# A change to a kernel

A Trainium2 kernel in raw Bass. Each change is traced through the code before it is run; then its result is given, and at the end why.

## The inputs

From the reference program:

~~~python
D_MODEL = 1024
BATCH = 1
SEQ = 128
DEPTH = 2
DEC_BATCH = 1
DEC_SEQ = 512
PAST_LEN = 128
GRID_W = 64
Q_BLOCK = 128
EPS = 1e-6
ROPE_THETA = 10000.0
N_MLA = (DEPTH + 1) // 2
N_GQA = DEPTH // 2
MLA_HEADS = 16
MLA_NOPE = 64
MLA_ROPE = 32
MLA_V = 64
Q_LORA = 384
KV_LORA = 256
KV_DIM = KV_LORA + MLA_ROPE
MLA_SCALE = 1.0 / math.sqrt(MLA_NOPE + MLA_ROPE)
GQA_HEADS = 16
GQA_KV_HEADS = 4
GQA_GROUP = GQA_HEADS // GQA_KV_HEADS
GQA_HEAD_DIM = 64
GQA_SCALE = 1.0 / math.sqrt(GQA_HEAD_DIM)
N_GROUPS = 4
EXPERTS_PER_GROUP = 4
N_EXPERTS = N_GROUPS * EXPERTS_PER_GROUP
TOP_K = 2
EXPERT_FF = 256
kernel_name = "hybrid_mla_gqa_hmoe_diffusion_step"
_drawn_inputs = setup_inputs
def setup_inputs(seed: int = 0) -> dict:
    key = jax.random.key(seed)
    ks = iter(jax.random.split(key, 40))
    f32 = jnp.float32
    D = D_MODEL
    def nrm(shape, scale):
        return scale * jax.random.normal(next(ks), shape, f32)
    def gain(shape):
        return 1.0 + 0.05 * jax.random.normal(next(ks), shape, f32)
    return {
        "x_prompt": nrm((BATCH, SEQ, D), 1.0),
        "x_sample": nrm((DEC_BATCH, DEC_SEQ, D), 1.0),
        "cache_mla": nrm((DEC_BATCH, N_MLA, PAST_LEN, KV_DIM), 1.0),
        "cache_gqa": nrm((DEC_BATCH, N_GQA, PAST_LEN, 2, GQA_KV_HEADS, GQA_HEAD_DIM), 1.0),
        "c": nrm((DEC_BATCH, D), 1.0),
        "c_ctx": nrm((D,), 1.0),
        "ada_w": nrm((DEPTH, D, 6 * D), 0.5 * D ** -0.5),
        "ada_b": nrm((DEPTH, 6 * D), 0.01),
        "norm_mix": gain((DEPTH, D)),
        "norm_ffn": gain((DEPTH, D)),
        "mla_w_dq": nrm((N_MLA, D, Q_LORA), D ** -0.5),
        "mla_q_norm": gain((N_MLA, Q_LORA)),
        "mla_w_uq": nrm((N_MLA, Q_LORA, MLA_HEADS * (MLA_NOPE + MLA_ROPE)), Q_LORA ** -0.5),
        "mla_w_dkv": nrm((N_MLA, D, KV_DIM), D ** -0.5),
        "mla_kv_norm": gain((N_MLA, KV_LORA)),
        "mla_w_uk": nrm((N_MLA, KV_LORA, MLA_HEADS, MLA_NOPE), KV_LORA ** -0.5),
        "mla_w_uv": nrm((N_MLA, KV_LORA, MLA_HEADS, MLA_V), KV_LORA ** -0.5),
        "mla_w_o": nrm((N_MLA, MLA_HEADS * MLA_V, D), (MLA_HEADS * MLA_V) ** -0.5),
        "gqa_w_qkv": nrm((N_GQA, D, (GQA_HEADS + 2 * GQA_KV_HEADS) * GQA_HEAD_DIM), D ** -0.5),
        "gqa_q_norm": gain((N_GQA, GQA_HEAD_DIM)),
        "gqa_k_norm": gain((N_GQA, GQA_HEAD_DIM)),
        "gqa_w_o": nrm((N_GQA, GQA_HEADS * GQA_HEAD_DIM, D), (GQA_HEADS * GQA_HEAD_DIM) ** -0.5),
        "moe_w_group": nrm((DEPTH, D, N_GROUPS), D ** -0.5),
        "moe_b_group": nrm((DEPTH, N_GROUPS), 0.01),
        "moe_w_expert": nrm((DEPTH, D, N_EXPERTS), D ** -0.5),
        "moe_b_expert": nrm((DEPTH, N_EXPERTS), 0.01),
        "moe_w_gate": nrm((DEPTH, N_EXPERTS, D, EXPERT_FF), D ** -0.5),
        "moe_w_up": nrm((DEPTH, N_EXPERTS, D, EXPERT_FF), D ** -0.5),
        "moe_w_down": nrm((DEPTH, N_EXPERTS, EXPERT_FF, D), EXPERT_FF ** -0.5),
        "final_norm": gain((D,)),
    }
def setup_inputs(seed=0):
    import zlib
    import numpy as np
    out = dict(_drawn_inputs(seed))
    spreads = {}
    factors = {'cache_mla': 4.451,
     'cache_gqa': 5.08,
     'ada_b': 3.662,
     'mla_q_norm': 8.0,
     'gqa_q_norm': 8.0,
     'moe_b_group': 5.744,
     'moe_b_expert': 8.0}
    for name, (base, spread) in spreads.items():
        noise = np.random.default_rng([zlib.crc32(name.encode()), seed]).standard_normal(out[name].shape)
        drawn = base * np.exp(spread * noise) if base else spread * noise
        out[name] = __import__('jax').numpy.asarray(drawn.astype(out[name].dtype))
    for name, factor in factors.items():
        out[name] = (out[name] * factor).astype(out[name].dtype)
    return out
~~~

## The kernel

This version passes the check below. Parts that the changes do not touch are left out, as marked.

~~~python
from contextlib import ExitStack
import numpy as np
import concourse.bass as bass
from concourse import mybir
F32 = mybir.dt.float32
I32 = mybir.dt.int32
ALU = mybir.AluOpType
ACT = mybir.ActivationFunctionType
AX = mybir.AxisListType
ds = bass.ds
P = 128
D = 1024
KD = D // P
NTILE = 5
LAT = NTILE - 1
# ... lines 16 to 21 left out
NOPE, ROPE, VD = 64, 32, 64
QD = NOPE + ROPE
QL, KVL = 384, 256
KV = KVL + ROPE
KVH, HD = 4, 64
NG, EPG = 4, 4
NE = NG * EPG
NR = NG + NE
# ... lines 30 to 32 left out
SLOT_TILES = (PAIRS - NE) // P + NE
OVER = SLOT_TILES - NE
# ... lines 35 to 46 left out
HALF_OUT, CTX_OUT = (13, 18), 11
# ... lines 48 to 55 stand in the diff
MAKE_AT = (0, 1, 3, 6, 7, 8)
ADA_AT = (2, 9)
PROMPT_AT = 4
NQ, NK = HEADS * HD, KVH * HD
SCALE = (QD ** -0.5, HD ** -0.5)
# ... lines 61 to 67 stand in the diff
C_CQ = C_SG + LAT * HD
# ... lines 69 to 76 left out
C_DUM = C_TO + OVER
# ... lines 78 to 85 stand in the diff
    return ap.unsqueeze(2).broadcast_to([ap.shape[0], ap.shape[1], n])
def split(ap, a):
    return ap.rearrange("p (a b) -> p a b", a=a)
XB = 32
XQ = P // XB
# ... lines 91 to 101 left out
RWC = 32
def program(nc, ctx, A, O):
# ... lines 104 to 108 left out
    def S(name, layer=None):
        key = name if layer is None else f"{name}_{layer}"
        if key not in sems:
            sems[key] = ctx.enter_context(nc.semaphore(key))
        return sems[key]
    const = sb("const", C_END)
    X = sb("X", NTILE * D)
    colb = sb("colb", VB_END)
    cond = sb("cond", 2 * KD)
    modc = sb("modc", 2 * MODC)
    modt = sb("modt", P)
    mod_vec = sb("mod_vec", 2 * P + 1)
    qkn_row = sb("qkn_row", 2 * HD)
    rbias, rw = sb("rbias", 2 * NR), sb("rw", KD * RWC)
    ssq_half = sb("ssq_half", 1)
    ssq, rstd, st = sb("ssq", NTILE), sb("rstd", NTILE), sb("st", 2 * NTILE)
    hst, hsum, hinv = sb("hst", HEADS), sb("hsum", HEADS), sb("hinv", HEADS)
    pst = sb("pst", 3 * (HEADS + KVH))
    arena = sb("arena", ARENA)
    expert, first_row, slot_i = sb("expert", SLOT_TILES, I32), sb("first_row", SLOT_TILES, I32), sb("slot_i", 2 * NTILE, I32)
    rounds = sb("rounds", 2, I32)
    ps = ctx.enter_context(nc.psum_tensor("ps", [P, 8 * BANK], F32))
    slots = nc.dram_tensor("slot_rows", (ROWS, D), F32).ap()
    modraw = [nc.dram_tensor(f"mod_raw{l}", (ADA_G, 2, 6 * D), F32).ap() for l in range(2)]
    modrow = [nc.dram_tensor(f"mod_rows{l}", (2, 6, D), F32).ap() for l in range(2)]
    ident, ones, tri = const[:, C_ID:C_ID + P], const[:, C_ONE:C_ONE + P], const[:, C_TRI:C_TRI + P]
    def bank(b, n=BANK, at=0):
        return ps[:, b * BANK + at:b * BANK + at + n]
    def ring(at, n):
        return arena[:, at:at + n]
    def ar(at, n):
        return arena[:, RING + at:RING + at + n]
# ... lines 141 to 147 stand in the diff
    m_key, m_ql, m_rope, kvn_row = ar(17280, NKEYT * KV), ar(25216, 2 * QL), ar(25984, 2 * ROPE), ar(9216, KVL)
    x_junk, m_junk = ar(13312, D), ar(5376, QL + KVL)
    m_V, m_kT, m_qT = ar(0, NKEYT * D), ar(6144, 4 * KEYS), ar(9216, 4 * TOK)
    m_ckvT, m_qlT = ar(11776, 2 * KEYS), ar(13312, 3 * TOK)
    g_qT, g_V, g_kT = ar(0, HEADS * TOK), ar(10240, NKEYT * NK), ar(15872, KVH * G_KEYS)
    g_qk, g_a, g_b, g_cache = ar(17664, 2 * (NQ + NK)), ar(20224, NQ + NK), ar(21504, NQ + NK), ar(14848, NK)
    xn = [lambda t, o=o: ar(o + (t % 2) * D, D) for o in (21120, 23040)]
# ... lines 155 to 160 left out
    mod_raw = (ar(26624, AW), ar(26624 + AW, AW))
    modg, zeros = ar(27392, ADA_G * P), ar(25216, D)
    vecb = modg[:, 0:P]
    e_h, e_hT, e_junk, e_r, e_row = ar(0, NTILE * D), ar(6144, 2 * D), ar(8192, D), ar(9216, 1024), ar(11776, 4 * D)
    e_LT, e_first = ar(10816, P), ar(10944, TOK)
    gate_m, norm_row = ar(11776, 2 * D), ar(13824, D)
# ... lines 167 to 184 left out
        half, at = divmod(it - 1, 2)
# ... lines 186 to 191 left out
        at = (s % 2) * 2 * BANK
# ... lines 193 to 204 left out
    def oT_block(l, m, it, n=1):
# ... lines 206 to 222 stand in the diff
    def item(name):
# ... lines 224 to 237 left out
    def slot_of(name, cols):
        s = place[name][0]
        return ring(s * SLOT, cols)
    def wait_landed(pe, name, more=0, less=0):
# ... lines 242 to 258 stand in the diff
        def load(sem, dst, src, cols, off=0):
            kk = src.shape[0] // P
            w = split(dst[:, 0:kk * cols], kk)
            src = src.rearrange("(k p) n -> p k n", p=P)
            ha = (kk + 1) // 2
# ... lines 264 to 272 stand in the diff
            for m, name in enumerate(("moe_w_gate", "moe_w_up")):
                src = A[name][l][ds(e, 1)].rearrange("e (p k) n -> p (e k n)", p=P)
                sp.dma_start(w[:, m], src).then_inc(S(f"ring_landed{s}"), 16)
        def load_dn(l, t, e):
            s = place[("dn", l, t)][0]
            w = split(ring(s * SLOT, 2 * D), 2)
            src = A["moe_w_down"][l][ds(e, 1)].rearrange("e (k p) n -> p (e k) n", p=P)
            for k in range(2):
                sp.dma_start(w[:, k:k + 1], src[:, k:k + 1]).then_inc(S(f"ring_landed{s}"), 16)
        def load_rows(l, t, u, used=None):
# ... lines 283 to 285 left out
            for q in range(XQ):
                dst = split(e_xs[q * XB:(q + 1) * XB, (u % 2) * D:(u % 2 + 1) * D], P // XB)
                src = slots[ds(row, P), q * (D // XQ):(q + 1) * (D // XQ)].rearrange("(r b) c -> b r c", b=XB)
                sp.dma_start(dst, src).then_inc(S(f"xs_landed{u % 2}", l), 16)
        def expert_of(t):
            return sp.value_load(expert[0:1, ds(t, 1)], min_val=0, max_val=NE - 1)
        def experts(l):
            load_gu(l, 0, 0)
            if l:
                sp.wait_ge(S("pv_done"), wide_done(PAIR - 1, HALF[1]))
            load_gu(l, 1, 1)
# ... lines 297 to 303 stand in the diff
            load_dn(l, 1, 1)
            load_rows(l, 3, 1, 2)
            R = rounds_needed(sp, l)
            def turn(t, u, before=None):
                e, e_next = expert_of(t), expert_of(t + 1)
                sp.wait_ge(S("gu_done", l), t)
# ... lines 310 to 330 left out
        def after_slot(s, n, R):
            kind, l, t = order[n - NSLOT]
            sp.wait_ge(S("gu_done" if kind == "gu" else "y_done", l), R * 2 + (t - LOOPED + 1))
            sp.nop().then_inc(S("slots_used"), 1)
            with sp.Fori(0, ROUNDS) as i:
                with sp.If(i >= R):
                    sp.nop().then_inc(S(f"ring_landed{s}"), 32)
        for j in range(ADA_START):
# ... lines 339 to 360 stand in the diff
            if b == 1:
                sp.wait_ge(S("gathered0"), 32)
# ... lines 363 to 369 stand in the diff
        for t in range(NTILE):
            sp.wait_ge(S("y_ready"), t + 1)
            dst = O[0][0] if t == 0 else O[1][0, (t - 1) * P:t * P, :]
            sp.dma_start(dst, y_rows[:, t * D:(t + 1) * D]).then_inc(S("results_stored"), 16)
        sp.wait_ge(S("results_stored"), 16 * NTILE)
# ... lines 375 to 380 stand in the diff
        for a in range(0, ROWS, KD * P):
            b = min(a + KD * P, ROWS)
            n = (b - a) // P
            pool.dma_start(slots[a:b, :].rearrange("(p r) n -> p r n", r=n), bmid(zeros, n)).then_inc(S("table_zeroed"), 16)
        pool.wait_ge(S("table_zeroed"), 16 * ZEROINGS)
        for l in range(2):
            for t in range(NTILE):
                pool.wait_ge(S("slotted"), NTILE * l + t + 1)
# ... lines 389 to 396 stand in the diff
                    pool.wait_ge(S("combined", l), t - 3)
# ... lines 398 to 402 left out
    @block.scalar
# ... lines 404 to 409 stand in the diff
        act.activation(cond[:], colb[:, VB_COND:VB_COND + 2 * KD], ACT.Silu).then_inc(S("cond_ready"), 1)
        def square(t, junk):
            act.activation(junk, xt(t), ACT.Square, accum_out=ssq[:, t:t + 1]).then_inc(S("squared"), 1)
            act.drain()
        def root(name, a, b, batch=0):
            n = STATS[name][1] + batch + 1
            act.wait_ge(S("mean"), n)
# ... lines 417 to 435 stand in the diff
            k = b - a
            for v in range(2):
                act.dma_start(split(modg[v * k:(v + 1) * k], ADA_G),
                              modraw[l][:, v, a * P:b * P].rearrange("g (k p) -> k g p", p=P)).then_inc(S("mod_landed"), 16)
# ... lines 440 to 446 stand in the diff
                    .then_inc(S("mod_stored"), 16)
        def rows_in(dst, l, c, v, sem):
            act.dma_start(dst, modrow[l][v, c:c + 1, :].broadcast_to([P, D])).then_inc(sem, 16)
# ... lines 450 to 480 left out
        def hook(l, m, r):
# ... lines 482 to 490 left out
            if (m, r) == (7, 6):
                act.wait_ge(S("mod_stored"), 32 * (l + 1))
# ... lines 493 to 504 stand in the diff
                    act.wait_ge(S("logits_part"), NTILE * l + t - 1)
# ... lines 506 to 514 left out
            def parts_out(t):
                act.wait_ge(S("logits_part"), NTILE * l + t + 1)
# ... lines 517 to 523 stand in the diff
                if 2 <= t:
# ... lines 525 to 530 left out
                if t == LAT:
# ... lines 532 to 534 left out
                    act.activation(e_junk[:, BANK:D], xt(LAT)[:, BANK:D], ACT.Square, accum_out=ssq[:, LAT:NTILE]).then_inc(S("squared"), 1)
# ... lines 536 to 546 stand in the diff
            def sil(t, u):
                act.wait_ge(S("gu_done", l), t + 1)
                act.activation(e_sil[:, (u % 2) * FF:(u % 2 + 1) * FF], bank(2 + u % 2, FF), ACT.Silu).then_inc(S("sil_ready", l), 1)
            def y_out(t, u, r, last=False):
# ... lines 551 to 556 left out
                row = act.value_load(first_row[0:1, ds(t, 1)], min_val=0, max_val=SPARE_ROW)
# ... lines 558 to 564 stand in the diff
# ... lines 565 to 571 left out
            for k in range(SLOT_TILES - LOOPED):
                if k + 1 < SLOT_TILES - LOOPED:
# ... lines 574 to 589 stand in the diff
# ... lines 590 to 594 left out
            for at in (NOPE, QD):
                last = act.activation(split(m_kT[at:at + ROPE], 4)[:, :, j * P:(j + 1) * P], bmid(bank(5, P, 2 * P)[0:ROPE], 4), ACT.Copy)
# ... lines 597 to 603 stand in the diff
# ... lines 604 to 606 left out
            if t == 0:
                act.wait_ge(S("proj_out", 0), 1)
                act.dma_start(O[2][0, 0], m_key[:, 5 * KV:6 * KV]).then_inc(S("state_stored", 0), 16)
# ... lines 610 to 638 left out
        def turned_g(t):
# ... lines 640 to 646 left out
            for half, at, n, start in g_keys_of(j):
                last = act.activation(split(g_kT[half * HD:(half + 1) * HD, :], KVH)[:, :, at:at + n],
                                      split(bank(7)[0:HD, :], KVH)[:, :, start:start + n], ACT.Copy)
# ... lines 650 to 656 stand in the diff
# ... lines 657 to 683 left out
    def _(dve):
        def settle():
            dve.drain()
        nc.vector.memset(ps[:, 5 * BANK:8 * BANK], 0.0).then_inc(S("parts_cleared"), 1)
# ... lines 688 to 697 stand in the diff
            settle()
            nc.vector.tensor_tensor(m, m, mod_vec[0:rows, 0:P], ALU.add)
            settle()
# ... lines 701 to 709 stand in the diff
            nc.vector.tensor_scalar(st[:, a:b], ssq[:, a:b], 1.0 / D, EPS, ALU.mult, ALU.add).then_inc(S("mean"), 1)
            dve.wait_ge(S("root"), first + batch + 1)
            nc.vector.reciprocal(rstd[:, a:b], st[:, NTILE + a:NTILE + b])
# ... lines 713 to 730 stand in the diff
        def residual(l, it):
# ... lines 732 to 737 left out
            nc.vector.tensor_tensor(xt(it), xt(it), mix, ALU.add).then_inc(S("mix_out"), 1)
# ... lines 739 to 781 left out
        def hook(l, m, r):
# ... lines 783 to 794 left out
            if l and m:
                if r == CTX_OUT - PER_PAIR:
                    prompt_out(l, m - 1)
                for half in range(2):
                    if r == HALF_OUT[half] - PER_PAIR:
# ... lines 800 to 808 stand in the diff
# ... lines 809 to 829 left out
        def post_g(t):
# ... lines 831 to 856 left out
            settle()
# ... lines 858 to 871 stand in the diff
# ... lines 872 to 902 left out
        def pick(l, t):
            lg, o, m = rt(T_LG, NR), rt(T_O, NR), rt(T_M, G5)
            dve.wait_ge(S("logits"), NTILE * l + t + 1)
            op(nc.vector.tensor_tensor(lg, bank(2, NR, P), rbias[:, l * NR:(l + 1) * NR], ALU.add)).then_inc(S("logits_in"), 1)
            first_max(o, lg, m, rt(T_MX, G5), rt(T_SC, NR), G5)
            op(nc.vector.scalar_tensor_tensor(rt(T_E2, NE), o[:, 0:NE], MASKED, lg[:, 0:NE], ALU.mult, ALU.add))
            first_max(rt(T_O2, NE), rt(T_E2, NE), rt(T_M2, NG), rt(T_MX2, NG), rt(T_SC, NE), NG)
            og, m12 = o[:, NE:NR], rt(T_M12, 2 * NE)
            nc.vector.tensor_tensor(split(m12[:, 0:NE], NG), split(o[:, 0:NE], NG), blast(og, EPG), ALU.mult)
            op(nc.vector.tensor_tensor(split(m12[:, NE:], NG), split(rt(T_O2, NE), NG), blast(og, EPG), ALU.mult))
            M = rt(R_M + t * NE, NE)
            op(nc.vector.tensor_tensor(M, m12[:, 0:NE], m12[:, NE:], ALU.add)).then_inc(S("picked"), 1)
            if t == 0:
                nc.vector.tensor_copy(rt(R_BEF + NE, NE), M)
            elif t + 1 < NTILE:
                nc.vector.tensor_tensor(rt(R_BEF + (t + 1) * NE, NE), rt(R_BEF + t * NE, NE), M, ALU.add)
            d = rt(T_D, NG)
            nc.vector.tensor_scalar(rt(R_SH + t * NG, NG), lg[:, NE:NR], m[:, NG:G5], None, ALU.subtract)
            op(nc.vector.tensor_tensor(d, rt(T_M2, NG), m[:, 0:NG], ALU.subtract))
            op(nc.vector.tensor_tensor(d, d, og, ALU.mult))
            last = nc.vector.tensor_reduce(rt(R_SH + NTILE * NG + t, 1), d, AX.X, ALU.add)
            settle()
            return last
# ... lines 926 to 936 left out
        def routing(l):
# ... lines 938 to 950 left out
            src = nt
            for k, dst in ((1, cs), (2, c2), (4, cs), (8, c2)):
                nc.vector.tensor_copy(dst[:, 0:k], src[:, 0:k])
                op(nc.vector.tensor_tensor(dst[:, k:NE], src[:, k:NE], src[:, 0:NE - k], ALU.add))
                src = dst
# ... lines 956 to 971 left out
            nc.vector.tensor_copy(first_row[:, 0:NE], const[:, C_EB:C_EB + NE])
            nc.vector.tensor_copy(first_row[:, NE:], row)
# ... lines 974 to 990 stand in the diff
                if t >= 2:
                    pick(l, t - 2)
# ... lines 993 to 1019 left out
            for half in range(2):
                c = slice(half * BANK, (half + 1) * BANK)
                nc.vector.scalar_tensor_tensor(h[:, c], h[:, c], rstd[:, LAT:NTILE], e_row[:, 3 * D:4 * D][:, c],
                                               ALU.mult, ALU.add).then_inc(S("h_ready") if half else S("half_h"), 1)
# ... lines 1024 to 1030 stand in the diff
            def xsT(t, u, r=0):
# ... lines 1032 to 1057 left out
            for k in range(SLOT_TILES - LOOPED):
# ... lines 1059 to 1061 left out
                if k + 1 < SLOT_TILES - LOOPED:
# ... lines 1063 to 1069 stand in the diff
            nc.vector.scalar_tensor_tensor(a, b, w_pair[:, NTILE + t:NTILE + t + 1], a, ALU.mult, ALU.add)
            settle()
            nc.vector.tensor_tensor(a, a, gate_m[:, v * D:(v + 1) * D], ALU.mult)
            settle()
            nc.vector.tensor_tensor(xt(t), xt(t), a, ALU.add).then_inc(S("combined", l), 1)
# ... lines 1075 to 1100 left out
    def _(pe):
        mm = nc.tensor.matmul
        def turn(out, in_, rows=P):
            return nc.tensor.transpose(out, in_, ident[0:rows, 0:rows])
        pe.wait_ge(S("first_inputs"), 16 * len(first_inputs))
        turn(bank(4, VB_END), vecb[0:VB_END], VB_END).then_inc(S("cols_turned"), 1)
# ... lines 1107 to 1113 stand in the diff
                for g in range(ADA_G):
                    k = ADA_G * r + g
# ... lines 1116 to 1132 stand in the diff
                if t == 0:
                    pe.wait_ge(*landed)
# ... lines 1135 to 1141 stand in the diff
                pe.wait_ge(S("oT_latent"), PAIR + l * 2 * PAIR)
# ... lines 1143 to 1154 left out
        def spare_free(l, m, r):
# ... lines 1156 to 1162 stand in the diff
            g = l * STEPS
# ... lines 1164 to 1209 left out
            for s in range(STEPS + 8 if l else STEPS + 4):
# ... lines 1211 to 1227 left out
                elif s >= 4:
# ... lines 1229 to 1236 stand in the diff
                pe.wait_ge(S("proj_out", 0), t + 1)
# ... lines 1238 to 1243 left out
            turn(ps[0:ROPE, 5 * BANK + 2 * P:5 * BANK + 3 * P], key[:, KVL:KV]).then_inc(S("turned", 0), 1)
        def turn_keys_g(t):
# ... lines 1246 to 1255 left out
            for h in range(KVH):
# ... lines 1257 to 1265 stand in the diff
                    turn_tile(l, t + 1)
# ... lines 1267 to 1329 left out
        def experts(l):
# ... lines 1331 to 1365 left out
            def feed_first(t, half):
                if t == 0 and half == 0:
                    pe.wait_ge(S("mix_out"), NTILE * l + LAT)
# ... lines 1369 to 1375 left out
            for t in range(NTILE):
# ... lines 1377 to 1383 stand in the diff
# ... lines 1384 to 1460 left out
        heads(1, score_g, lambda h, j: g_V[:, j * NK + (h // 4) * HD:j * NK + (h // 4 + 1) * HD], hook)
        experts(1)
# ... lines 1463 to 1468 stand in the diff
    row, col = (t // GRID_W).astype(np.float32), (t % GRID_W).astype(np.float32)
    for dim, at_c, at_s in ((ROPE, C_CM, C_SM), (HD, C_CG, C_SG)):
# ... lines 1471 to 1473 left out
        for f, at in ((np.cos, at_c), (np.sin, at_s)):
# ... lines 1475 to 1495 left out
def kernel(**inputs):
# ... lines 1497 to 1500 left out
    lay = {n: x for n, x in a.items() if n not in small}
    one, no = np.ones((KD, P), np.float32), np.zeros((KD, 1), np.float32)
    rows = []
    for l in range(2):
        gain = {1: a["norm_mix"][l].reshape(KD, P), 4: a["norm_ffn"][l].reshape(KD, P)}
        for v in range(2):
            for c in range(6):
# ... lines 1508 to 1514 stand in the diff
    lay["mla_w_uk"] = a["mla_w_uk"].reshape(KVL, HEADS * NOPE)
# ... lines 1516 to 1518 left out
    A = {n: nc.dram_tensor(f"in_{n}", x.shape, mybir.dt.from_np(x.dtype), kind="ExternalInput").ap() for n, x in lay.items()}
    shapes = ((1, P, D), (1, LAT * P, D), (1, 1, P, KV), (1, 1, P, 2, KVH, HD))
    O = [nc.dram_tensor(f"out_{i}", s, F32, kind="ExternalOutput").ap() for i, s in enumerate(shapes)]
# ... lines 1522 to 1525 left out
~~~

## The check

Each version is built for the chip and then run in the instruction-level simulator with its race detector on. The run must end, and the outputs must be finite and agree with the reference within bounds. A version can fail by a data race, a semaphore race, a deadlock, NaN or inf, wrong values, a read of memory that it has not written, or a refusal by the build. The simulator fills memory that was never written with NaN and refuses most reads of bytes that still belong to an earlier tile.

## Change 1, to the kernel above

~~~diff
--- before.py
+++ after.py
@@ -48,8 +48,13 @@
 ADA_G = 4
 ADA_Q = P // ADA_G
 AW = 384
-ADA_N = 6 * D // AW
 ADA_START = 6
+ADA_ITEMS = [(0, a, min(AW, 2 * D - a)) for a in range(0, 2 * D, AW)] + [(0, a, min(AW, 6 * D - a)) for a in range(2 * D, 6 * D, AW)]
+ADA_0 = len(ADA_ITEMS)
+ADA_ITEMS += [(1, a, AW) for a in range(0, 6 * D, AW)]
+ADA_ALL = len(ADA_ITEMS)
+ADA_PART = {(0, 1): ADA_0, (1, 0): ADA_0 + 6, (1, 1): ADA_ALL}
+ADA_FROM = (ADA_START, 7, 9, 11, 14, ADA_0)
 PART_ROWS = ((0, 2 * KD), (2 * KD, 6 * KD))
 KCH, QCH = KEYS // 2, TOK // 2
 MAKES = ("k", "k", "q", "q", "q", "q")
@@ -61,7 +66,8 @@
 ROUNDS = (SLOT_TILES - 2) // 2
 LOOPED = 2 * ROUNDS
 MASKED = -3.0e38
-C_ID, C_ONE, C_TRI, C_CM = 0, P, 2 * P, 3 * P
+C_ID, C_PS, C_ONE = 0, P, P + 4
+C_TRI, C_CM = C_ONE + P, C_ONE + 2 * P
 C_SM = C_CM + LAT * ROPE
 C_CG = C_SM + LAT * ROPE
 C_SG = C_CG + LAT * HD
@@ -78,8 +84,8 @@
 C_IO = C_DUM + OVER
 C_END = C_IO + P
 MODC = 4 * KD
-STATS = {"mix0": (0, 0), "ffn0": (1, 1), "mix1": (2, 6), "ffn1": (3, 9), "end": (4, 14)}
-VB_COND, VB_QN, VB_END = 0, 16, 19
+STATS = {"mix0": (0, 0), "ffn0": (1, 5), "mix1": (2, 10), "ffn1": (3, 13), "end": (4, 18)}
+VB_COND, VB_QN, VB_BIAS, VB_GAIN, VB_END = 0, 16, 19, 35, 43
 def bmid(ap, n):
     return ap.unsqueeze(1).broadcast_to([ap.shape[0], n, ap.shape[1]])
 def blast(ap, n):
@@ -141,7 +147,7 @@
     def xt(t):
         return X[:, t * D:(t + 1) * D]
     w_wo0, w_wo1, w_uq = ring(0, SLOT), ring(SLOT, SLOT), ring(SLOT, 6144)
-    ada_slot = (ring(10240, KD * AW), ring(13312, KD * AW), ring(0, KD * AW), ring(3072, KD * AW))
+    ada_slot = (ring(10240, KD * AW), ring(13312, KD * AW), ring(0, KD * AW), ring(3072, KD * AW), ar(6144, KD * AW), ar(9728, KD * P))
     gate_a = ar(17664, 2 * D)
     y_rows = ring(0, NTILE * D)
     w_dq, w_dkv, w_uk, w_uv = ar(0, KD * QL), ar(3072, KD * KV), ar(15232, 2 * D), ar(19008, 2 * D)
@@ -206,17 +212,19 @@
         at = m * TOK + it * P
         return oT[l][:, at:at + n * P]
     def ada_bank(j):
-        return bank(6 + j % 2, AW) if j < ADA_N else bank(7, AW)
+        return bank(6 + j % 2 if j < ADA_0 else 7, ADA_ITEMS[j][2])
     def ada_at(j):
-        return ada_slot[j] if j < 4 else ada_slot[j % 2]
+        return ada_slot[j if j < ADA_START else j % 2][:, 0:KD * ADA_ITEMS[j][2]]
     def ada_landed(j):
         if j < ADA_START:
             return S(f"ada_first{j}"), 32
         return S(f"ada_landed{j % 2}"), 32 * ((j - ADA_START) // 2 + 1)
     def ada_in(l, m):
-        return [ADA_N + 2 * m, ADA_N + 2 * m + 1] if l == 0 else []
+        return [ADA_0 + 2 * m, ADA_0 + 2 * m + 1] if l == 0 else []
     def ada_between(t):
-        return [ADA_START + 2 * t, ADA_START + 2 * t + 1]
+        return range(ADA_FROM[t], ADA_FROM[t + 1])
+    def raw_stored(b, n):
+        return 32 * sum(j % 2 == b for j in range(ADA_START, n))
     def mix_bank(it):
         return 6 if it % 2 == 0 else 4
     place, uses, order = {}, [0] * NSLOT, []
@@ -242,17 +250,17 @@
         s, v, _ = place[name]
         pe.wait_ge(S(f"ring_landed{s}"), more + (v - less))
     def rounds_needed(eng, l):
-        eng.wait_ge(S("routed", l), 1)
+        eng.wait_ge(S("routed"), l + 1)
         return eng.value_load(rounds[0:1, 0:1], min_val=1, max_val=ROUNDS)
-    first_inputs = [(vecb[0:VB_END], A["vec_b"]), (const[:], A["const"])]
-    inputs = [(X[:, 0:D], A["x_prompt"][0]), (split(X[:, D:], LAT), A["x_sample"][0].rearrange("(t p) n -> p t n", p=P)),
-              (m_key[:, 0:KV], A["cache_mla"][0, 0]),
-              (kvn_row, A["mla_kv_norm"][0:1, :].broadcast_to([P, KVL])),
-              (qkn_row[:, 0:HD], A["gqa_q_norm"][0:1, :].broadcast_to([P, HD])),
-              (qkn_row[:, HD:2 * HD], A["gqa_k_norm"][0:1, :].broadcast_to([P, HD]))]
+    first_inputs = [(vecb[0:VB_END], A["vec_b"]), (const[:, 0:C_ONE], A["const"][:, 0:C_ONE])]
+    inputs = [(m_key[:, 0:KV], A["cache_mla"][0, 0]),
+              (kvn_row, A["mla_kv_norm"][0:1, :].broadcast_to([P, KVL]))]
+    late_inputs = [(const[:, C_ONE:], A["const"][:, C_ONE:]),
+                   (qkn_row[:, 0:HD], A["gqa_q_norm"][0:1, :].broadcast_to([P, HD])),
+                   (qkn_row[:, HD:2 * HD], A["gqa_k_norm"][0:1, :].broadcast_to([P, HD]))]
     for l in range(2):
-        inputs.append((rbias[:, l * NR + NE:(l + 1) * NR], A["moe_b_group"][l:l + 1, :].broadcast_to([P, NG])))
-        inputs.append((rbias[:, l * NR:l * NR + NE], A["moe_b_expert"][l:l + 1, :].broadcast_to([P, NE])))
+        late_inputs.append((rbias[:, l * NR + NE:(l + 1) * NR], A["moe_b_group"][l:l + 1, :].broadcast_to([P, NG])))
+        late_inputs.append((rbias[:, l * NR:l * NR + NE], A["moe_b_expert"][l:l + 1, :].broadcast_to([P, NE])))
     block = ctx.enter_context(nc.Block())
     @block.sync
     def _(sp):
@@ -264,9 +272,10 @@
             sp.dma_start(w[:, 0:ha], src[:, 0:ha, off:off + cols]).then_inc(sem, 16)
             sp.dma_start(w[:, ha:kk], src[:, ha:kk, off:off + cols]).then_inc(sem, 16)
         def load_ada(j):
-            if j >= 4:
-                sp.wait_ge(S("ada_made"), j - 3 if j < ADA_START else j - 1)
-            load(ada_landed(j)[0], ada_at(j), A["ada_w"][j // ADA_N], AW, (j % ADA_N) * AW)
+            l, at, w = ADA_ITEMS[j]
+            if j >= ADA_START:
+                sp.wait_ge(S("ada_made"), j - 1)
+            load(ada_landed(j)[0], ada_at(j), A["ada_w"][l], w, at)
         def load_gu(l, t, e):
             s = place[("gu", l, t)][0]
             w = split(ring(s * SLOT, SLOT), 2)
@@ -297,7 +306,7 @@
             sp.wait_ge(S("mixed"), NTILE * (l + 1))
             load_dn(l, 0, 0)
             load_gu(l, 2, 2)
-            sp.wait_ge(S("rows_scattered", l), 16 * 2 * NTILE)
+            sp.wait_ge(S("rows_scattered"), 32 * NTILE * l + 16 * 2 * NTILE)
             load_rows(l, 1, 1)
             load_rows(l, 2, 0)
             sp.wait_ge(S("gu_done", l), 1)
@@ -339,22 +348,23 @@
             load_ada(j)
         load(S("dq_landed"), w_dq, A["mla_w_dq"][0], QL)
         load(S("dkv_landed"), w_dkv, A["mla_w_dkv"][0], KV)
-        sp.wait_ge(S("mod_landed"), 64)
+        for t in range(1, NTILE):
+            sp.dma_start(xt(t), A["x_sample"][0, (t - 1) * P:t * P, :]).then_inc(S(f"x_landed{t}"), 16)
         for j in range(ADA_START, ADA_START + 4):
             load_ada(j)
         load(S("uk_landed"), w_uk, A["mla_w_uk"], D)
         load(S("uv_landed"), w_uv, A["mla_w_uv"], D)
-        for j in range(ADA_START + 4, ADA_N - 2):
+        for j in range(ADA_START + 4, ADA_0 - 2):
             load_ada(j)
         load(S("uq_landed"), w_uq, A["mla_w_uq"], HEADS * P)
-        for j in range(ADA_N - 2, ADA_N):
+        for j in range(ADA_0 - 2, ADA_0):
             load_ada(j)
         load(S("wo_landed", 0), w_wo0, A["mla_w_o"][0], BANK, 0)
-        for j in range(ADA_N, 2 * ADA_N):
+        for j in range(ADA_0, ADA_ALL):
             load_ada(j)
         sp.wait_ge(S("made"), len(MAKES) * PAIR)
         load(S("wo_landed", 0), w_wo1, A["mla_w_o"][0], BANK, BANK)
-        sp.wait_ge(S("ada_made"), 2 * ADA_N)
+        sp.wait_ge(S("ada_made"), ADA_ALL)
         R = experts(0)
         for b in range(3):
             sem = after_experts((f"qkv{b}", 1, 0), R)
@@ -363,7 +373,7 @@
             load(sem, slot_of((f"qkv{b}", 1, 0), SLOT), A["gqa_w_qkv"][0], BANK, b * BANK)
         n = place[("qkv2", 1, 0)][2] + 1
         after_slot((n + 2) % NSLOT, n, R)
-        sp.wait_ge(S("projected", 1), NTILE)
+        sp.wait_ge(S("projected"), NTILE + NTILE)
         load(S("wo_landed", 1), w_wo0, A["gqa_w_o"][0], BANK, 0)
         load(S("wo_landed", 1), w_wo1, A["gqa_w_o"][0], BANK, BANK)
         experts(1)
@@ -375,6 +385,9 @@
     @block.gpsimd
     def _(pool):
         pool.memset(rw[:], 0.0).then_inc(S("router_cleared"), 1)
+        pool.wait_ge(S("ada_made"), ADA_START)
+        for dst, src in late_inputs:
+            pool.dma_start(dst, src).then_inc(S("late_inputs"), 16)
         pool.wait_ge(S("turned_out", 0), NKEYT)
         pool.memset(zeros, 0.0).then_inc(S("zero_made"), 1)
         pool.wait_ge(S("zero_made"), 1)
@@ -389,8 +402,8 @@
                 for c in range(2):
                     pool.indirect_dma_start(
                         slots, bass.IndirectOffsetOnAxis(ap=slot_i[:, 2 * t + c:2 * t + c + 1], axis=0),
-                        e_h[:, t * D:(t + 1) * D], None).then_inc(S("rows_scattered", l), 16)
-            pool.wait_ge(S("rows_scattered", l), 16 * 2 * NTILE)
+                        e_h[:, t * D:(t + 1) * D], None).then_inc(S("rows_scattered"), 16)
+            pool.wait_ge(S("rows_scattered"), 32 * NTILE * l + 16 * 2 * NTILE)
             pool.wait_ge(S("last_stored"), 32 * (l + 1))
             for t in range(NTILE):
                 if t >= 4:
@@ -404,6 +417,7 @@
     def _(act):
         for dst, src in first_inputs:
             act.dma_start(dst, src).then_inc(S("first_inputs"), 16)
+        act.dma_start(xt(0), A["x_prompt"][0]).then_inc(S("x_landed0"), 16)
         for dst, src in inputs:
             act.dma_start(dst, src).then_inc(S("inputs"), 16)
         act.wait_ge(S("cols_ready"), 1)
@@ -417,19 +431,21 @@
             act.activation(st[:, NTILE + a:NTILE + b], st[:, a:b], ACT.Sqrt).then_inc(S("root"), 1)
         def mod_out(j):
             act.wait_ge(S("ada_made"), j + 1)
-            if j >= 2:
-                act.wait_ge(S(f"mod_raw_out{j % 2}"), 32 * (j // 2))
-            raw = mod_raw[j % 2]
+            if 2 <= j < ADA_START + 2:
+                act.wait_ge(S("mod_summed"), j - 1)
+            if j >= ADA_START + 2:
+                act.wait_ge(S(f"mod_raw_out{j % 2}"), raw_stored(j % 2, j))
+            l, at, w = ADA_ITEMS[j]
+            raw = mod_raw[j % 2][:, 0:w]
             act.activation(raw, ada_bank(j), ACT.Copy).then_inc(S("ada_out"), 1)
-            act.wait_ge(S("ada_out"), j + 1)
-            at = (j % ADA_N) * AW
-            for v in range(2):
-                act.dma_start(modraw[j // ADA_N][:, v, at:at + AW], raw[v::ADA_Q]).then_inc(S(f"mod_raw_out{j % 2}"), 16)
+            if j >= ADA_START:
+                act.wait_ge(S("ada_out"), j + 1)
+                for v in range(2):
+                    act.dma_start(modraw[l][:, v, at:at + w], raw[v::ADA_Q]).then_inc(S(f"mod_raw_out{j % 2}"), 16)
         def mod_fetch(l, part):
-            made = ADA_N * l + (ADA_N if part else ADA_START)
             for b in range(2):
-                act.wait_ge(S(f"mod_raw_out{b}"), 16 * made)
-            n = 2 * l + part
+                act.wait_ge(S(f"mod_raw_out{b}"), raw_stored(b, ADA_PART[l, part]))
+            n = 2 * l + part - 1
             if n:
                 act.wait_ge(S("mod_ready"), n)
             a, b = PART_ROWS[part]
@@ -440,7 +456,7 @@
                 at = (2 * l + v) * 6 * KD
                 act.dma_start(mod_vec[v * k:(v + 1) * k, :], A["vec_m"][at + a:at + b]).then_inc(S("mod_landed"), 16)
         def mod_store(l):
-            act.wait_ge(S("mod_ready"), 2 * l + 2)
+            act.wait_ge(S("mod_ready"), 2 * l + 1)
             k = 4 * KD
             for v in range(2):
                 act.dma_start(modrow[l][v, 2:6].rearrange("c (k p) -> (c k) p", p=P), modt[v * k:(v + 1) * k, :])\
@@ -493,12 +509,12 @@
                 act.wait_ge(S("made"), len(MAKES) * PAIR)
                 for v in range(2):
                     for n, c in ((0, 4), (1, 3)):
-                        rows_in(e_row[:, (2 * v + n) * D:(2 * v + n + 1) * D], l, c, v, S("rows_e", l))
+                        rows_in(e_row[:, (2 * v + n) * D:(2 * v + n + 1) * D], l, c, v, S("rows_e"))
                 act.wait_ge(S("router_cleared"), 1)
                 act.dma_start(split(rw[:], KD)[:, :, NE:NR], A["moe_w_group"][l].rearrange("(k p) n -> p k n", p=P))\
-                    .then_inc(S("router_landed", l), 16)
+                    .then_inc(S("router_landed"), 16)
                 act.dma_start(split(rw[:], KD)[:, :, 0:NE], A["moe_w_expert"][l].rearrange("(k p) n -> p k n", p=P))\
-                    .then_inc(S("router_landed", l), 16)
+                    .then_inc(S("router_landed"), 16)
         def experts(l):
             def hT_out(t):
                 if t >= 2:
@@ -517,7 +533,7 @@
                 act.activation(e_LT, bank(2, P), ACT.Copy).then_inc(S("parts_out"), 1)
             act.wait_ge(S("pv_done"), wide_done(PAIR - 1, HALF[1]) if l else PV0)
             for v in range(2):
-                rows_in(gate_a[:, v * D:(v + 1) * D], l, 2, v, S("gates_a", l))
+                rows_in(gate_a[:, v * D:(v + 1) * D], l, 2, v, S("gates_a"))
             if l == 0:
                 mod_fetch(1, 0)
             for t in range(NTILE + 2):
@@ -536,11 +552,11 @@
                     act.drain()
                 if t < NTILE:
                     root(f"ffn{l}", t, t + 1, t)
-            act.wait_ge(S("shifted", l), 1)
-            act.activation(r_ex, r_sh, ACT.Exp).then_inc(S("r_exp", l), 1)
+            act.wait_ge(S("shifted"), l + 1)
+            act.activation(r_ex, r_sh, ACT.Exp).then_inc(S("r_exp"), 1)
             act.wait_ge(S("h_ready"), NTILE * l + NTILE)
             for v in range(2):
-                rows_in(gate_m[:, v * D:(v + 1) * D], l, 5, v, S("gates_m", l))
+                rows_in(gate_m[:, v * D:(v + 1) * D], l, 5, v, S("gates_m"))
             if l == 0:
                 act.dma_start(g_V[:, 0:NK], A["cache_gqa"][0, 0, :, 1].rearrange("t h d -> t (h d)")).then_inc(S("cache_landed"), 16)
                 act.dma_start(g_cache, A["cache_gqa"][0, 0, :, 0].rearrange("t h d -> t (h d)")).then_inc(S("cache_landed"), 16)
@@ -558,7 +574,7 @@
                 act.dma_start(slots[ds(row, P), :], y).then_inc(stored, 16)
             act.wait_ge(S("second_fed"), l + 1)
             act.activation(e_xsT[:, BANK:D], bank(5), ACT.Copy).then_inc(S("first_half"), 1)
-            act.wait_ge(S("rows_scattered", l), 16 * 2 * NTILE)
+            act.wait_ge(S("rows_scattered"), 32 * NTILE * l + 16 * 2 * NTILE)
             act.drain().then_inc(S("y_out", l), 1)
             for b in range(2):
                 act.drain().then_inc(S(f"y_stored{b}", l), 16)
@@ -574,16 +590,14 @@
                     sil(R * 2 + (k + 1), k + 1)
                 y_out(R * 2 + k, k, R + k // 2, k >= SLOT_TILES - LOOPED - 2)
         r_sh, r_ex = e_r[:, R_SH:R_SH + NTILE * (NG + 1)], e_r[:, R_EX:R_EX + NTILE * (NG + 1)]
-        mod_out(0)
-        act.wait_ge(S("inputs"), 16 * len(inputs))
-        for t in range(NTILE):
+        def x_stats(t):
+            act.wait_ge(S(f"x_landed{t}"), 16)
             square(t, x_junk)
-            if t in (0, 2, 4):
-                mod_out(1 + t // 2)
-        root("mix0", 0, NTILE)
-        for j in range(4, ADA_START):
+            root("mix0", t, t + 1, t)
+        x_stats(0)
+        for j in range(ADA_START):
             mod_out(j)
-        mod_fetch(0, 0)
+        x_stats(1)
         def turned_m(t):
             j = t if t > 0 else 5 if t == 0 else 0
             act.wait_ge(S("turned", 0), t + 2)
@@ -597,7 +611,9 @@
             last.then_inc(S("turned_out", 0), 1)
         turned_m(-1)
         for t in range(NTILE):
-            act.wait_ge(S("projected", 0), t + 1)
+            if t + 2 < NTILE:
+                x_stats(t + 2)
+            act.wait_ge(S("projected"), t + 1)
             act.activation(m_junk[:, 0:QL], bank(2, QL), ACT.Square, accum_out=pst[:, 0:1])
             act.activation(m_junk[:, QL:QL + KVL], bank(3, KVL), ACT.Square, accum_out=pst[:, 1:2]).then_inc(S("proj_squared", 0), 1)
             act.wait_ge(S("proj_mean", 0), t + 1)
@@ -650,7 +666,7 @@
             last.then_inc(S("turned_out", 1), 1)
         turned_g(-1)
         for t in range(NTILE):
-            act.wait_ge(S("projected", 1), t + 1)
+            act.wait_ge(S("projected"), NTILE + t + 1)
             if t >= 2:
                 act.wait_ge(S("turned", 1), t)
             act.activation(g_qk[:, (t % 2) * (NQ + NK):(t % 2 + 1) * (NQ + NK)], ps[:, 2 * BANK:2 * BANK + NQ + NK], ACT.Copy)
@@ -688,10 +704,10 @@
         dve.wait_ge(S("cols_turned"), 1)
         nc.vector.tensor_copy(colb[:], bank(4, VB_END)).then_inc(S("cols_ready"), 1)
         def modulation(l, part):
-            n = 2 * l + part + 1
+            n = 2 * l + part
             rows = 2 * (PART_ROWS[part][1] - PART_ROWS[part][0])
             dve.wait_ge(S("mod_landed"), 64 * n)
-            if n == 3:
+            if n == 2:
                 dve.wait_ge(S("mod_stored"), 32)
             m = modt[0:rows, :]
             nc.vector.tensor_reduce(m, modg[0:rows].rearrange("p (g n) -> p n g", g=ADA_G), AX.X, ALU.add)
@@ -701,9 +717,17 @@
             nc.vector.scalar_tensor_tensor(m, m, mod_vec[0:rows, 2 * P:2 * P + 1], mod_vec[0:rows, P:2 * P],
                                            ALU.add, ALU.mult).then_inc(S("mod_ready"), 1)
             if part == 0:
-                dve.wait_ge(S("mod_turned"), l + 1)
-                nc.vector.tensor_copy(modc[:, MODC * l:MODC * (l + 1)], bank(4 - l, MODC)).then_inc(S("mod_cols"), 1)
+                dve.wait_ge(S("mod_turned"), 1)
+                nc.vector.tensor_copy(modc[:, MODC * l:MODC * (l + 1)], bank(4 - l, MODC))
                 settle()
+        def first_columns():
+            dve.wait_ge(S("mod_summed"), ADA_START)
+            m = split(modc[:, 0:MODC], 2)
+            nc.vector.tensor_tensor(m, split(bank(4, MODC), 2), bmid(colb[:, VB_BIAS:VB_GAIN], 2), ALU.add)
+            settle()
+            nc.vector.scalar_tensor_tensor(m[:, :, KD:2 * KD], m[:, :, KD:2 * KD], 1.0, bmid(colb[:, VB_GAIN:VB_END], 2),
+                                           ALU.add, ALU.mult)
+            settle()
         def row_stats(name, a, b, batch=0):
             phase, first = STATS[name]
             dve.wait_ge(S("squared"), NTILE * phase + b)
@@ -713,18 +737,18 @@
             settle()
         def norm(l, t):
             if t >= 2:
-                dve.wait_ge(S("n_turned", l), t - 1)
-            nc.vector.tensor_scalar(xn[l](t), xt(t), rstd[:, t:t + 1], None, ALU.mult).then_inc(S("xn_ready", l), 1)
+                dve.wait_ge(S("n_turned"), NTILE * l + t - 1)
+            nc.vector.tensor_scalar(xn[l](t), xt(t), rstd[:, t:t + 1], None, ALU.mult).then_inc(S("xn_ready"), 1)
         def mod_cols(l, t):
             v = 0 if t == 0 else 1
-            dve.wait_ge(S("n_turned", l), t + 1)
+            dve.wait_ge(S("n_turned"), NTILE * l + t + 1)
             if t >= 2:
-                dve.wait_ge(S("projected", l), t - 1)
+                dve.wait_ge(S("projected"), NTILE * l + t - 1)
             for k in range(KD):
                 at = MODC * l + 2 * KD * v + k
                 last = nc.vector.tensor_scalar(hT[l](t)[:, k * P:(k + 1) * P], ps[:, k * P:(k + 1) * P],
                                                modc[:, at + KD:at + KD + 1], modc[:, at:at + 1], ALU.mult, ALU.add)
-            last.then_inc(S("hT_ready", l), 1)
+            last.then_inc(S("hT_ready"), 1)
         def rope(out0, out1, cs, sn):
             nc.vector.tensor_tensor(out0, cs[..., 0], sn[..., 1], ALU.subtract)
             return nc.vector.tensor_tensor(out1, sn[..., 0], cs[..., 1], ALU.add)
@@ -800,9 +824,11 @@
                         half_out(m - 1, half)
             if (m, r) == (0, 7):
                 modulation(l, 1)
-        dve.wait_ge(S("inputs"), 16 * len(inputs))
-        row_stats("mix0", 0, NTILE)
         def post_m(t):
+            if t == 0:
+                dve.wait_ge(S("inputs"), 16 * len(inputs))
+            if t == 1:
+                dve.wait_ge(S("late_inputs"), 16 * len(late_inputs))
             dve.wait_ge(S("proj_squared", 0), t + 1)
             nc.vector.tensor_scalar(pst[:, 2:3], pst[:, 0:1], 1.0 / QL, EPS, ALU.mult, ALU.add)
             nc.vector.tensor_scalar(pst[:, 3:4], pst[:, 1:2], 1.0 / KVL, EPS, ALU.mult, ALU.add).then_inc(S("proj_mean", 0), 1)
@@ -858,14 +884,18 @@
         def projection(l, post):
             for t in range(NTILE):
                 if t + 2 < NTILE:
+                    if l == 0:
+                        row_stats("mix0", t + 2, t + 3, t + 2)
                     norm(l, t + 2)
                 if t + 1 < NTILE:
                     mod_cols(l, t + 1)
                 post(t)
+        row_stats("mix0", 0, 1)
         norm(0, 0)
+        first_columns()
+        mod_cols(0, 0)
+        row_stats("mix0", 1, 2, 1)
         norm(0, 1)
-        modulation(0, 0)
-        mod_cols(0, 0)
         projection(0, post_m)
         def values_out(j):
             dve.wait_ge(S("v_made"), j + 1)
@@ -974,17 +1004,17 @@
             nc.vector.tensor_copy(expert[:, 0:NE], const[:, C_TI:C_TI + NE])
             nc.vector.tensor_copy(rounds[:, 0:1], rnd)
             nc.vector.tensor_scalar(rounds[:, 1:2], rnd, 2.0, -1.0, ALU.mult, ALU.add)
-            nc.vector.tensor_copy(expert[:, NE:], te).then_inc(S("routed", l), 1)
+            nc.vector.tensor_copy(expert[:, NE:], te).then_inc(S("routed"), 1)
             ex = rt(R_EX, T5 * (NG + 1))
-            dve.wait_ge(S("r_exp", l), 1)
+            dve.wait_ge(S("r_exp"), l + 1)
             op(nc.vector.tensor_reduce(den, split(ex[:, 0:T5 * NG], T5), AX.X, ALU.add))
             op(nc.vector.scalar_tensor_tensor(den, ex[:, T5 * NG:], 1.0, den, ALU.add, ALU.mult))
             op(nc.vector.reciprocal(w_pair[:, 0:T5], den))
             op(nc.vector.tensor_tensor(w_pair[:, T5:], w_pair[:, 0:T5], ex[:, T5 * NG:], ALU.mult)).then_inc(S("weighted"), 1)
             settle()
         def experts(l):
-            dve.wait_ge(S("gates_a", l), 16 * 2)
-            dve.wait_ge(S("rows_e", l), 16 * 4)
+            dve.wait_ge(S("gates_a"), 32 * l + 16 * 2)
+            dve.wait_ge(S("rows_e"), 64 * l + 16 * 4)
             if l == 0:
                 modulation(1, 0)
             for t in range(LAT):
@@ -1024,7 +1054,7 @@
             pick(l, NTILE - 2)
             choose_first(NTILE - 3)
             place_rows(l, NTILE - 2)
-            pick(l, NTILE - 1).then_inc(S("shifted", l), 1)
+            pick(l, NTILE - 1).then_inc(S("shifted"), 1)
             choose_first(NTILE - 2)
             place_rows(l, NTILE - 1)
             choose_first(NTILE - 1)
@@ -1063,7 +1093,7 @@
                     hid(R * 2 + (k + 1), k + 1)
         def combine(l, t):
             if t == 0:
-                dve.wait_ge(S("gates_m", l), 32)
+                dve.wait_ge(S("gates_m"), 32 * l + 32)
             dve.wait_ge(S("scaled"), NTILE * l + t + 1)
             a, b = e_g[t % 4][:, 0:D], e_g[t % 4][:, D:2 * D]
             v = 0 if t == 0 else 1
@@ -1107,7 +1137,7 @@
         def ada(j):
             c = cond[:].rearrange("p (v k) -> p k v", v=2)
             pe.wait_ge(*ada_landed(j))
-            if 2 <= j < ADA_N:
+            if 2 <= j < ADA_0:
                 pe.wait_ge(S("ada_out"), j - 1)
             w = split(ada_at(j), KD)
             for r in range(KD // ADA_G):
@@ -1116,17 +1146,17 @@
                     last = mm(ada_bank(j)[ADA_Q * g:ADA_Q * g + 2, :], c[:, k], w[:, k], start=r == 0, stop=r == KD // ADA_G - 1)
             last.then_inc(S("ada_made"), 1)
         def turn_mods(l):
-            pe.wait_ge(S("mod_ready"), 2 * l + 1)
+            pe.wait_ge(S("mod_ready"), 2 * l)
             turn(bank(4 - l, MODC), modt[0:MODC, :], MODC).then_inc(S("mod_turned"), 1)
         def turn_tile(l, t):
-            pe.wait_ge(S("xn_ready", l), t + 1)
+            pe.wait_ge(S("xn_ready"), NTILE * l + t + 1)
             if t:
-                pe.wait_ge(S("hT_ready", l), t)
+                pe.wait_ge(S("hT_ready"), NTILE * l + t)
             for k in range(KD):
                 last = turn(ps[:, k * P:(k + 1) * P], xn[l](t)[:, k * P:(k + 1) * P])
-            last.then_inc(S("n_turned", l), 1)
+            last.then_inc(S("n_turned"), 1)
         def project(l, t, parts, out_sem):
-            pe.wait_ge(S("hT_ready", l), t + 1)
+            pe.wait_ge(S("hT_ready"), NTILE * l + t + 1)
             if t:
                 pe.wait_ge(out_sem, t)
             for b, (w, cols, landed) in enumerate(parts):
@@ -1135,7 +1165,7 @@
                 w = split(w[:, 0:KD * cols], KD)
                 for k in range(KD):
                     last = mm(bank(2 + b, cols), hT[l](t)[:, k * P:(k + 1) * P], w[:, k], start=k == 0, stop=k == KD - 1)
-            last.then_inc(S("projected", l), 1)
+            last.then_inc(S("projected"), 1)
         def mix(l, it, part):
             if it == 0 and part == 0:
                 pe.wait_ge(S("wo_landed", l), 64)
@@ -1156,7 +1186,7 @@
             more = l == 0 and m + 1 < PAIR
             pe.wait_ge(S("made_out"), len(MAKES) * (m + 1) + sum(at < r for at in MAKE_AT) if more else len(MAKES) * PAIR)
             pe.wait_ge(S("made_even"), 2 * (m + 1) + sum(at < r for at in MAKE_AT[0:2]) if more else 2 * PAIR)
-            pe.wait_ge(S("ada_out"), ADA_N + 2 * m + sum(at < r for at in ADA_AT) if l == 0 else 2 * ADA_N)
+            pe.wait_ge(S("ada_out"), ADA_0 + 2 * m + sum(at < r for at in ADA_AT) if l == 0 else ADA_ALL)
             if l * PAIR + m + (r > PROMPT_AT):
                 pe.wait_ge(S("oT_prompt"), l * PAIR + m + (r > PROMPT_AT))
         def heads(l, score, v_of, hook):
@@ -1229,8 +1259,20 @@
                     pair((s - 4) // 2, s % 2)
         pe.wait_ge(S("cond_ready"), 1)
         pe.wait_ge(S("parts_cleared"), 1)
+        def sum_parts(j):
+            pe.wait_ge(S("ada_out"), j + 1)
+            l, at, w = ADA_ITEMS[j]
+            for a in range(0, w, P):
+                k = (at + a) // P
+                last = mm(bank(4, MODC)[:, k::2 * KD], mod_raw[j % 2][:, a:a + P], const[:, C_PS:C_PS + 2], start=True, stop=True)
+            last.then_inc(S("mod_summed"), 1)
         for j in range(ADA_START):
             ada(j)
+            if j:
+                sum_parts(j - 1)
+            if j == ADA_START - 2:
+                turn_tile(0, 0)
+        sum_parts(ADA_START - 1)
         def turn_keys_m(t):
             j = t if t > 0 else 5 if t == 0 else 0
             if t >= 0:
@@ -1257,9 +1299,10 @@
                 last = turn(ps[0:HD, 7 * BANK + h * P:7 * BANK + (h + 1) * P], k[:, h * HD:(h + 1) * HD])
             last.then_inc(S("turned", 1), 1)
         def projection(l, parts, turn_keys, out_sem):
-            turn_tile(l, 0)
-            if l == 0:
-                turn_mods(0)
+            if l:
+                turn_tile(l, 0)
+            else:
+                pe.wait_ge(S("inputs"), 16 * len(inputs))
             turn_keys(-1)
             for t in range(NTILE):
                 if t + 1 < NTILE:
@@ -1377,7 +1420,7 @@
                 mix(l, t, 0)
                 if t >= 2:
                     if t == 2:
-                        pe.wait_ge(S("router_landed", l), 32)
+                        pe.wait_ge(S("router_landed"), 32 * l + 32)
                     logits_part(t - 2)
                 mix(l, t, 1)
                 if t >= 2:
@@ -1463,6 +1506,8 @@
 def constants():
     c = np.zeros((P, C_END), np.float32)
     c[:, C_ID:C_ID + P] = np.eye(P)
+    for v in range(2):
+        c[v::ADA_Q, C_PS + v] = 1.0
     c[:, C_ONE:C_ONE + P] = 1.0
     c[:, C_TRI:C_TRI + P] = np.triu(np.ones((P, P)), 1)
     t = np.arange(LAT * P)
@@ -1508,7 +1553,8 @@
                 bias = a["ada_b"][l].reshape(6, KD, P)[c]
                 rows.append(np.concatenate([bias, gain.get(c, one), no + (c in gain)], axis=1))
     lay["vec_m"] = np.ascontiguousarray(np.concatenate(rows))
-    lay["vec_b"] = np.concatenate([a["c_ctx"].reshape(-1, P), a["c"].reshape(-1, P), a["mla_q_norm"].reshape(-1, P)])
+    lay["vec_b"] = np.concatenate([a["c_ctx"].reshape(-1, P), a["c"].reshape(-1, P), a["mla_q_norm"].reshape(-1, P),
+                                   a["ada_b"][0].reshape(-1, P)[0:2 * KD], a["norm_mix"][0].reshape(-1, P)])
     uq = a["mla_w_uq"].reshape(QL, HEADS, QD)
     turned = uq[:, :, NOPE:].reshape(QL, HEADS, ROPE // 2, 2)[..., ::-1].reshape(QL, HEADS, ROPE)
     lay["mla_w_uq"] = np.ascontiguousarray(np.concatenate([uq, turned], axis=2).reshape(QL, HEADS * P))
~~~

### Trace

**Step 1. The hunks in order.**
- `ADA_ITEMS`, `ADA_PART` and `ADA_FROM` replace `ADA_N`. Constants gain `C_PS`, and `C_ONE` moves.
- `STATS` is renumbered, and `VB_BIAS`/`VB_GAIN` bring `VB_END` to 43.
- `ada_slot` gets six places, the new ones being ar(6144, 3072) and ar(9728, 1024). `ada_bank` and `ada_at` are rewritten, and `raw_stored` is added.
- Inputs split into first, `inputs` (2) and `late_inputs` (7, Pool queue). X arrives through `x_landed{t}`.
- SP: `load_ada` waits change and the `mod_landed` wait goes.
- ACT: `mod_out` skips DRAM for the first six, `mod_fetch`/`mod_store` counts shift, and `x_stats` is spread into the projection loop.
- DVE: `first_columns` replaces `modulation(0, 0)`, per-tile `row_stats` appear, and the `mod_cols` increment goes.
- PE: `sum_parts` writes bank 4, `turn_tile(0, 0)` moves earlier, and an `inputs` wait is added.
- Many per-layer semaphores merge into running ones.
- Host side: `C_PS` columns and longer `vec_b`.

**Step 2. Item list.** The first range gives starts 0, 384, 768, 1152, 1536, 1920, the last of width 128: six items. The range from 2048 gives 11, the last 256 wide, so `ADA_0` = 17 and `ADA_ALL` = 33. `ADA_FROM` = (6,7,9,11,14,17) covers 6..16. `ada_in` gives 17..32 for m = 0..7. `ADA_PART[(1,0)]` = 23 covers columns to 2304, above the needed 2048.

**Step 3. Are weight slots reused too early?** Items 0..5 have their own slots, and item 5 needs 8*128 = 1024 words, exactly its slot. Item 6 uses slot 0 after `ada_made` ≥ 5; item 7 after 6; item 8 after 7, which includes item 6; item 16 after 15. `w_uq` comes after item 14's load, which waited for 13. The new places 6144..9216 and 9728..10752 miss `w_dkv` (ends 5376), `m_junk` (ends 6016) and `kvn_row` (9216..9472). `m_kT` at 6144 is written by `turned_m`, after `mod_out(5)` has waited for `ada_made` 6. These bytes are safe among the printed buffers.

**Step 4. The first six sums.** `c[v::ADA_Q, C_PS + v]` sets rows v, 32+v, 64+v, 96+v. `ada` writes rows 32g and 32g+1. `sum_parts` uses a 128x128 stationary and a 128x2 moving operand, output `bank(4, 32)[:, k::16]`, two columns. Could unwritten rows bring NaN times 0? Banks 5..7 are memset and PE waits on `parts_cleared`, so they are zeros. Each `start=True` clears bits, not data (the Trainium skill's PSUM page), so earlier columns survive. Item 5 gives k = 15.

`first_columns` adds a [P,2,16] bias, then applies (m+1)*gain to columns 8..15, which is the old formula. `vec_b` has 8+8+3+16+8 = 43 rows, agreeing with `VB_END`.

**Step 5. Banks and `mod_raw` reuse.** `mod_out(2)` waits `mod_summed` ≥ 1, `mod_out(5)` ≥ 4, `mod_out(6)` ≥ 5, `mod_out(7)` ≥ 6; `mod_out(8)` waits `mod_raw_out0` ≥ 32, item 6's store. The bank 4 read of `colb` precedes `cond_ready`, which PE awaits. The only printed keys turn before `proj_out` targets bank 5; the lines that may touch bank 4 are left out.

**Step 6. Is there a cycle at the start?** ACT does `x_stats(0)`, DVE answers with mean, then `norm(0,0)`. PE does ada(0), ada(1), sum(0), ada(2), ..., ada(4), sum(3), `turn_tile(0,0)`, ada(5), sum(4), sum(5). ACT's `mod_out(5)` needs `ada_made` 6 and sum(3), both reachable. DVE's `first_columns` needs `mod_summed` 6, then tile 1's statistics follow ACT's `x_stats(1)`. In trip t = 0 ACT squares tile 2 and DVE meets it with `row_stats` for `squared` ≥ 3. Trip t = 2 squares tile 4, count 5. No cycle shows.

**Step 7. Counts.** `mix0` now has five batches, so later bases rise by 4: 5, 10, 13, 18. `mod_ready` goes (0,1)→1, (1,0)→2, (1,1)→3, matching `2*l`, `2*l+1` and n-1 in `mod_fetch`. `mod_landed` 64n matches four DMAs per fetch. `raw_stored(0,17)` = 192 and `raw_stored(1,17)` = 160. Merged names: `rows_e` 64 per layer, gates 32, router 32, scattered 160, `projected`, `n_turned` and `hT_ready` 5. All fit. No wait on `mod_cols` is printed.

**Step 8. Inputs.** PE waits for `inputs` before turning the cache tile. Ident and `C_PS` lie in columns 0..131, loaded under `first_inputs`. The rope tables cover only LAT tiles, and `post_m(1)` waits for all seven late inputs. `kvn_row` is awaited at `post_m(0)`.

**Step 9. Where do the squares go now?** `x_stats(t)` calls `square(t, x_junk)`, and `x_junk` is ar(13312, 1024), words 13312..14335. The same region holds `m_qlT` = ar(13312, 3*TOK) = 13312..15231, the transposed query latents for all five tiles in three chunks of 640. Before the change every square into `x_junk` for layer 0 came before `turned_m(-1)`. Now the loop contains `if t + 2 < NTILE: x_stats(t + 2)`, so squares of tiles 2, 3 and 4 are written at the tops of trips 0, 1 and 2.

Does `m_qlT` already hold data then? Its writes are not printed. The natural place is `turned_m(t)`, which empties PE's turned tile and sits in this pipeline; `m_ql` has just two buffers (`2 * QL`), so tile 0's latent must be turned before tile 2 fills its buffer. If `turned_m(0)` runs in trip 0 or trip 1, `x_stats(4)` at the top of trip 2 follows it. It overwrites chunk 0 entirely (13312..13951) and 384 columns of chunk 1. Tile 0's three columns begin at 13312, 13952 and 14592, so two are destroyed; tile 1 loses the same.

**Step 10. Does anything restore or separate them?** Later `turned_m` calls write only their own tile columns. No printed line moves `x_junk` or `m_qlT`. Both writers appear to be ACT, in queue order, and the squares are finite, so neither race nor NaN need appear. The queries made from `m_qlT` for the prompt and first latent tile would be formed from x² values. If `turned_m` lagged two trips, tile 0 would be emptied after `x_stats(4)` and nothing would be lost; the call's line is left out.

**Step 11. Weighing.** Sums, counts and slots close. The open fault is the scratch row aliasing `m_qlT` in trips 1 and 2, certain unless the unseen call lags by two trips. It would surface as finite, wrong attention outputs. The forecast is wrong values, with a pass as the alternative.

Verdict before the run: it gives wrong values (chance of passing: 36 in 100).

### Result

The version failed with a data race.

~~~text
RaceCondition: Single-core race (core 0)
WRITE(arena) without proper synchronization with prior op WRITE(arena) which is Activation instruction #40, but this WRITE is only synchronized with Activation instructions through #37.
Prior Instruction I-1223 : ACT Activation wait:S[turned_0]>=2 out=[dt.float32@arena_set+29696:[[44288, 128], [1, 128]]] in=[dt.float32@ps_set+2048:[[4096, 128], [1, 128]], 0, dt.float32@colb_set+16:[[43, 128], [1, 1]], 0] func=ActivationFunctionType.Identity 
Current Instruction I-1230 : ACT Activation wait:S[x_landed4]>=16 out=[dt.float32@arena_set+29696:[[44288, 128], [1, 1024]], dt.float32@ssq_set+4:[[5, 128], [1, 1]]] in=[dt.float32@X_set+4096:[[5120, 128], [1, 1024]], 0, 1, 0] func=ActivationFunctionType.Square  update:S[squared]++1
~~~

## Trying a fix

Step 9 found this: I-1223 is the 128-column prompt write at `m_qlT`'s start; I-1230 is `x_stats(4)` squaring into `x_junk`, also 29696 (13312 past an inferred `RING` of 16384). Step 10's dismissal of a race fails: the second write is synchronized only through #37, not #40.

~~~diff
--- before.py
+++ after.py
@@ -593,5 +593,5 @@
         def x_stats(t):
             act.wait_ge(S(f"x_landed{t}"), 16)
-            square(t, x_junk)
+            square(t, ar(10752, D))
             root("mix0", t, t + 1, t)
         x_stats(0)
~~~

Words 10752..11775 lie between item 5's weights and `m_ckvT`, so no square meets `m_qlT`. Printed `m_qT` covers them, but queries are likely made after the projections; by then DVE has awaited the fifth square and ACT has drained it. The risks are a scratch buffer in the left-out lines using these words, or a later race among the merged semaphores hidden by this first failure. Passing seems likelier than not. Chance of passing: 70 in 100.

The patched version passed the check.

The pass confirms that squares written at words 10752 to 11775 clear the reported pair and leave the outputs within bounds; the patched version was not run on a chip. The patch cures the fault for the check by removing the overlap, adds no order and gives up no part of the change. That the queries come later was a guess at left-out lines, which the pass bears out. No other printed line needs mending.

## Why change 1 failed

The deciding rule comes from the message: between two overlapping ScalarE writes the checker wants the completion of the earlier one shown, and queue order does not count. The `act.drain()` in `square` follows its own activation, so it comes too late to order that write after a latent written before it. The earlier kernel ran `square(t, x_junk)` for all five tiles before `turned_m(-1)`, so no latent was there yet.

On a chip. This kernel was not run on a chip.

The trace in hindsight. Step 9 found the right overlap, and its arithmetic for tile 0 holds: 13312 and 13952 lie inside the square's 13312 to 14335. Step 10's "Both writers appear to be ACT, in queue order" is true, as the message shows, but its conclusion that no race need appear is false for this check. It did not look for a wait between `turned_m(0)` and `x_stats(t + 2)`; `x_stats` begins with `act.wait_ge(S(f"x_landed{t}"), 16)`, a load's semaphore, which shows nothing about an earlier activation.

The `act.drain()` in `square` was a hint: in the earlier kernel it stands between the squares of tiles 1 and 2, which write the same scratch row with no wait between them.

Step 9's "tile 1 loses the same" is likely false. `x_stats(3)` is not in the reported pair, so `turned_m(0)` likely falls in trip 1 after it, and `turned_m(1)` after `x_stats(4)`. The wrong values that the verdict forecast were likely a second effect of the same overlap, which the run stopped too early to show; the patched version removes both. A wait or a drain before the square would have ordered the two writes and still left the prompt's latent overwritten.

To carry over, for the check. When work is moved into a later loop, recheck every scratch buffer it writes against the buffers live there, and for two overlapping writes on ScalarE look for a wait or a drain that proves the first complete, since for these this checker does not accept queue order.
